# A change to a kernel

A Trainium2 kernel in raw Bass. Each change is traced through the code before it is run; then its result is given, and at the end why.

## The inputs

From the reference program:

~~~python
D_MODEL = 1024
BATCH = 1
SEQ = 2048
DEPTH = 1
D_MIX = D_MODEL
HG_HEADS = 4
HG_DK = 128
HG_DV = 128
HG_WIDTH = HG_HEADS * HG_DV
HG_CHUNK = 64
AT_HEADS = 8
AT_HEAD_DIM = 64
AT_WIDTH = AT_HEADS * AT_HEAD_DIM
DILATED_PATTERNS = ((128, 1), (512, 4), (2048, 16))
ATT_BLOCK = 128
ROPE_THETA = 10000.0
NORM_EPS = 1e-6
IN_SPLITS = (HG_HEADS * HG_DK, HG_HEADS * HG_DK, HG_WIDTH, HG_WIDTH,
             AT_WIDTH, AT_WIDTH, AT_WIDTH, AT_WIDTH)
IN_COLS = sum(IN_SPLITS)
kernel_name = "hgrn2_dilated_attn_parallel_hybrid"
_drawn_inputs = setup_inputs
def setup_inputs(seed: int = 0) -> dict:
    key = jax.random.key(seed)
    ks = jax.random.split(key, 8)
    x = jax.random.normal(ks[0], (BATCH, SEQ, D_MODEL), jnp.float32)
    norm_w = 1.0 + 0.02 * jax.random.normal(ks[1], (DEPTH, D_MODEL), jnp.float32)
    w_in = jax.random.normal(ks[2], (DEPTH, D_MODEL, IN_COLS), jnp.float32) * D_MODEL ** -0.5
    hgrn_lb_logits = 0.5 * jax.random.normal(ks[3], (DEPTH + 1, HG_HEADS * HG_DK), jnp.float32)
    hg_norm_w = 1.0 + 0.02 * jax.random.normal(ks[4], (DEPTH, HG_HEADS * HG_DV), jnp.float32)
    w_out = jax.random.normal(ks[5], (DEPTH, D_MIX, D_MODEL), jnp.float32) * D_MIX ** -0.5
    final_norm_w = 1.0 + 0.02 * jax.random.normal(ks[6], (D_MODEL,), jnp.float32)
    return {"x": x, "norm_w": norm_w, "w_in": w_in, "hgrn_lb_logits": hgrn_lb_logits,
            "hg_norm_w": hg_norm_w, "w_out": w_out, "final_norm_w": final_norm_w}
def setup_inputs(seed=0):
    import zlib
    import numpy as np
    out = dict(_drawn_inputs(seed))
    spreads = {}
    factors = {'norm_w': 4.613, 'hgrn_lb_logits': 2.71, 'hg_norm_w': 7.514, 'final_norm_w': 2.738}
    for name, (base, spread) in spreads.items():
        noise = np.random.default_rng([zlib.crc32(name.encode()), seed]).standard_normal(out[name].shape)
        drawn = base * np.exp(spread * noise) if base else spread * noise
        out[name] = __import__('jax').numpy.asarray(drawn.astype(out[name].dtype))
    for name, factor in factors.items():
        out[name] = (out[name] * factor).astype(out[name].dtype)
    return out
~~~

## The kernel

This version passes the check below. Parts that the changes do not touch are left out, as marked.

~~~python
import itertools
from contextlib import ExitStack
import numpy as np
import concourse.bass as bass
from concourse import mybir
F32 = mybir.dt.float32
F32R = mybir.dt.float32r
I32 = mybir.dt.int32
ALU = mybir.AluOpType
ACT = mybir.ActivationFunctionType
P = 128
SEQ, D = 2048, 1024
KT_N = D // P
TILES = SEQ // P
HG_UNITS, AT_UNITS = 4, 4
DENSE = HG_UNITS
AT_BLOCKS = AT_UNITS * 4
AT_TILES = AT_UNITS * 16
HG_PIECES = 4 * (2 * HG_UNITS + 3)
GC = 256
PIECES = 4
X_SLOTS = 4
Q_SLOTS = 3
NEAR_SLOTS = 3
FAR_SLOTS = 6
AT_SLOTS = 3
MX_SLOTS = 4
BLOCKS = 4
BT = SEQ // BLOCKS
CH = BT // P
HD = 64
EPS = 1e-6
PARTS = 8
LEVELS = 5
MASKED = -1e30
ONE = 1
HG_STEPS = ([("P", 0), ("K", 0), ("L", 0), ("P", 1)] + [("T", t) for t in range(5)]
# ... lines 38 to 41 left out
SPLIT_AT = {"prologue": (1, 4, 7, 10), "hgrn": (8, 10, 11, 13)}
def tiles_before(kind, b):
    return sum(k == "T" for k, _ in HG_STEPS[:HG_STEPS.index((kind, b))])
def odd_before(kind, b):
    return tiles_before(kind, b) // 2 * 2
def blocks_before(kind, tile):
    return sum(k == kind for k, _ in HG_STEPS[:HG_STEPS.index(("T", tile))])
def filler_parts():
    groups = []
    for n in range(AT_BLOCKS):
        if n + 1 < AT_BLOCKS:
            groups += [("A", n + 1), ("B", n + 1)]
        groups.append(("Z", n))
    return [(kind, n, part) for kind, n in groups for part in range(PARTS)]
def filler_bank(kind, n):
    if n == 0 and kind != "Z":
        return 0 if kind == "A" else 7
    index = 3 * n + {"A": -1, "B": 0, "Z": 4}[kind]
    return 7 if index % 2 else 0
def far_slot(tile, kk):
    n = tile // CH
    full, g = n // BLOCKS, n % BLOCKS
    return full * CH * 10 + CH * (g * (g + 1) // 2) + (tile % CH) * (g + 1) + kk
def far_runs(tile):
    runs, kk, many = [], 0, tile // CH % BLOCKS + 1
    while kk < many:
        run = min(many - kk, FAR_SLOTS - far_slot(tile, kk) % FAR_SLOTS)
        runs.append((kk, run))
        kk += run
    return runs
def far_loads(tile):
    return sum(len(far_runs(z)) for z in range(tile % 2, tile + 1, 2))
def build(nc, x, w_groups, w_units, w_out, norm_w, gate_g, lb_logits, final_w, rope, near_mask, far_mask, tri_masks, out):
    vg_dram = nc.dram_tensor("values_gates", (HG_UNITS, SEQ, GC), F32, kind="Internal").ap()
    v_dram = nc.dram_tensor("values", (2, SEQ, GC), F32, kind="Internal").ap()
    mixed_dram = nc.dram_tensor("mixed", (SEQ, D // 2), F32, kind="Internal").ap()
    at_dram = nc.dram_tensor("attended", (D // 2, SEQ), F32, kind="Internal").ap()
    wt_dram = nc.dram_tensor("mix_weights", (AT_BLOCKS, 2, 2, BT), F32, kind="Internal").ap()
    stat_dram = nc.dram_tensor("far_stats", (AT_BLOCKS, BT * 4), F32, kind="Internal").ap()
    with ExitStack() as ctx:
        BASE = 1152
        def at(name, start, shape, dt=F32):
            return nc.alloc_sbuf_tensor_at(name, [P] + list(shape), dt, offset=BASE + 4 * start)
        def sem(name):
            return ctx.enter_context(nc.semaphore(name))
        bank = [ctx.enter_context(nc.psum_tensor(f"bank{i}", [P, 512], F32)) for i in range(8)]
        U_HI, U_LO, W_AT, STAGE, IDENT, SG, VG, ROOM_AT, NW = 0, 16384, 32768, 40960, 41984, 42112, 42368, 42880, 57040
        ROOM = NW - ROOM_AT
        u_hi = at("u_hi", U_HI, [KT_N, SEQ], F32R)
        u_lo = at("u_lo", U_LO, [KT_N, SEQ], F32R)
        w_hi = [at(f"w_hi{s}", W_AT + 4096 * s, [KT_N, GC], F32R) for s in range(2)]
        w_lo = [at(f"w_lo{s}", W_AT + 4096 * s + 2048, [KT_N, GC], F32R) for s in range(2)]
        stage = [at(f"stage{s}", STAGE + 512 * s, [2, GC]) for s in range(2)]
        ident = at("ident", IDENT, [P])
        vg_tile = [at(f"vg_tile{s}", VG + GC * s, [GC]) for s in range(2)]
        sg_tile = [at(f"sg_tile{s}", SG + P * s, [P]) for s in range(2)]
        nw = at("nw", NW, [KT_N])
        room = at("room", ROOM_AT, [ROOM])
        class Room:
            def __init__(self):
                self.at = 0
            def take(self, *shape):
                n = int(np.prod(shape))
                a = room[:, self.at:self.at + n]
                self.at += n
                assert self.at <= ROOM, self.at
                if len(shape) == 2:
                    a = a.rearrange("p (a b) -> p a b", a=shape[0])
                elif len(shape) == 3:
                    a = a.rearrange("p (a b c) -> p a b c", a=shape[0], b=shape[1])
                return a
# ... lines 113 to 131 left out
        p.at = r.at - 2 * CH * GC - 2 * CH
        xt = [p.take(D) for _ in range(2)]
        p2 = Room()
        p2.at = (3 * P + 2 * HG_UNITS + 2 + 3 * HG_UNITS + 16 + (HG_UNITS + 1) * P + P)
        xn = [p2.take(D) for _ in range(2)]
        xsq = p2.take(D)
        un = [p2.take(KT_N, P) for _ in range(2)]
# ... lines 139 to 147 left out
        def take(name, shape, dt=F32):
            where = spot[0]
            spot[0] += int(np.prod(shape))
            assert spot[0] <= NW, spot[0]
            return at(name, where, shape, dt), where
# ... lines 153 to 176 left out
        def late(name, shape, dt=F32):
            where = [next(strips) for _ in range(int(np.prod(shape)) // 512)]
            assert where[-1] - where[0] < D
            return at(name, where[0], shape, dt)
# ... lines 181 to 189 left out
        def gate_of(n):
            return last_gate[:, :] if n == AT_BLOCKS - 1 else gate[:, :]
        def y_bank(t, half):
            return ((bank[0], bank[7]) if t == 0 or t % 2 else (bank[3], bank[6]))[half]
        def turn_bank(t):
            return (bank[0], bank[7])[t] if t < 2 else bank[1 + t % 2]
# ... lines 196 to 199 left out
        un_done, uhi_done, ulo_done = sem("un_done"), sem("uhi_done"), sem("ulo_done")
        w_landed0, w_landed1, hi_done = sem("w_landed0"), sem("w_landed1"), sem("hi_done")
        lo_done, vz_ready, sig_done = sem("lo_done"), sem("vz_ready"), sem("sig_done")
# ... lines 203 to 227 left out
        weighed, sin_done, k_first, k_second = sem("weighed"), sem("sin_done"), sem("k_first"), sem("k_second")
        wo_landed = [sem(f"wo_landed{s}") for s in range(8)]
        wo_hi_done, wo_lo_pool, wo_lo_dve = sem("wo_hi_done"), sem("wo_lo_pool"), sem("wo_lo_dve")
        fw_landed, mT_mm, mhi_done = sem("fw_landed"), sem("mT_mm"), sem("mhi_done")
        mlo_done, y_ready, hsum_done = sem("mlo_done"), sem("y_ready"), sem("hsum_done")
        hsq_done, frs_done, fin_done = sem("hsq_done"), sem("frs_done"), sem("fin_done")
        fin_stored = [sem("fin_stored0"), sem("fin_stored1")]
        xr_landed = [sem(f"xr_landed{i}") for i in range(MX_SLOTS)]
        mx_landed = [sem(f"mx_landed{i}") for i in range(MX_SLOTS)]
        at_landed = [sem(f"at_landed{i}") for i in range(AT_SLOTS)]
        x_landed = [x_landed0, x_landed1, sem("x_landed2"), sem("x_landed3")]
        w_landed = [w_landed0, w_landed1]
        vg_stored = [vg_stored0, vg_stored1]
        vg_loaded = [vg_loaded0, vg_loaded1]
        out_stored = [out_stored0, out_stored1]
        fill = filler_parts()
        AHEAD = 12
        def fillers(tile, first, many):
            at_ = AHEAD + 6 * tile + first
            return fill[at_:at_ + many]
        def dst_of(piece):
            if piece < HG_PIECES:
                n, i = divmod(piece, 4)
                s = n % 2 if n <= 2 * HG_UNITS + 1 else 0
                return w_hi[s][:, 2 * i:2 * i + 2, :], w_lo[s][:, 2 * i:2 * i + 2, :], stage[piece % 2][:, :, :]
            if piece < HG_PIECES + 2:
                kind, half = 2, piece - HG_PIECES
            else:
                kind, half = divmod((piece - HG_PIECES - 2) % 6, 2)
            st_ = stage[piece % 2][:, :, :].rearrange("p a b -> p (a b)").rearrange("p (k c) -> p k c", k=4)
            rows = slice(4 * half, 4 * half + 4)
            if kind == 2:
                return z_hi[:, rows, :], z_lo[:, rows, :], st_
            cols = slice(P * kind, P * kind + P)
            return w_hi[1][:, rows, cols], w_lo[1][:, rows, cols], st_
        def gather_keys(queue, n, heads=(0, 1)):
            cols = slice((n % BLOCKS) * BT, (n % BLOCKS + 1) * BT)
            for h in heads:
                for z in range(2):
                    queue.dma_start(ks[h][64 * z:64 * z + 64, cols].bitcast(F32),
                                    turned[z][64 + 32 * h:96 + 32 * h, :, :].bitcast(F32)).then_inc(ks_landed, 16)
        def vz_bank(t, beside):
            return {"prologue": (bank[7], bank[0]), "hgrn": (bank[7], bank[4]), "dense": (bank[1], bank[2])}[beside][t % 2]
        def unit_pieces(v):
            first = HG_PIECES + 2 + 6 * (v - 1)
            return range(first, first + 6)
        ctx.enter_context(nc.allow_non_contiguous_dma(reason="strips of 512 bytes and more"))
        block = ctx.enter_context(nc.Block())
        @block.sync
        def _(sp):
            def after(semaphore, value):
                sp.wait_ge(semaphore, value)
                if not isinstance(value, int):
                    sp.sem_inc(passed_sp, 1)
            def load_piece(n, i):
                if not (isinstance(n, int) and 4 * n + i < 2):
                    after(lo_done, n * 4 + (i - 1))
                sp.dma_start(stage[i % 2][:, :, :],
                             w_groups[bass.ds(n, 1), :, 2 * i:2 * i + 2, :].rearrange("a p k c -> (a p) k c"))\
                    .then_inc(w_landed[i % 2], 16)
            def phase1_store(U, t, values=False):
                if values:
                    after(sig_done, U * 16 + (t + 1))
                    sp.dma_start(v_dram[U - HG_UNITS, t * P:(t + 1) * P, :], vg_tile[t % 2][:, :]).then_inc(vg_stored[t % 2], 16)
                    return
                after(gated, U * 16 + (t + 1))
                sp.dma_start(vg_dram[bass.ds(U, 1), t * P:(t + 1) * P, :].rearrange("a t c -> (a t) c"),
                             vg_tile[t % 2][:, :]).then_inc(vg_stored[t % 2], 16)
            for counted in (q_read, f_read, kt_read, st_ready, out_done0, out_done1, lev_ready, kt_mm,
                            u_mm, osq_done, rs_done, fk_ready, o_mm, out_stored0, out_stored1):
                sp.sem_inc(counted, ONE)
            sp.dma_start(nw[:, :], norm_w).then_inc(const_ready, 16)
            def load_x(t):
                sp.dma_start(xt[t % X_SLOTS], x[t * P:(t + 1) * P, :]).then_inc(x_landed[t % X_SLOTS], 16)
            load_x(0)
            load_piece(0, 0)
            load_x(1)
            load_piece(0, 1)
            sp.dma_start(lb_in, lb_logits).then_inc(lb_landed, 16)
            sp.dma_start(g_all, gate_g).then_inc(g_landed, 16)
            load_x(2)
            load_piece(0, 2)
            load_x(3)
            load_piece(0, 3)
            sp.dma_start(tri, tri_masks).then_inc(tri_landed, 16)
            for step in range(TILES + 5):
                if step >= 5:
                    phase1_store(0, step - 5)
                if step - 3 in SPLIT_AT["prologue"]:
                    load_piece(1, SPLIT_AT["prologue"].index(step - 3))
                if step + X_SLOTS < TILES:
                    after(xn_done, step + 1)
                    load_x(step + X_SLOTS)
            def hg_unit(u, last):
                def load_vg(b):
                    if b == 0:
                        after(vg_stored[0], u * 128 + 128)
                        after(vg_stored[1], u * 128 + 128)
                    after(out_stored[b % 2], u * 32 + (16 * (b // 2) + ONE))
                    src = vg_dram[bass.ds(u, 1), b * BT:(b + 1) * BT, :]
                    sp.dma_start(vg_blk[b % 2], src.rearrange("a (c t) n -> (a t) c n", c=CH))\
                        .then_inc(vg_loaded[b % 2], 16)
# ... lines 330 to 355 left out
            def load_mixed(t):
                sp.dma_start(mx[t % MX_SLOTS][:, :], mixed_dram[t * P:(t + 1) * P, :]).then_inc(mx_landed[t % MX_SLOTS], 16)
            def load_residual(t):
                sp.dma_start(xr[t % MX_SLOTS][:, :], x[t * P:(t + 1) * P, :]).then_inc(xr_landed[t % MX_SLOTS], 16)
            def load_attended(t):
                sp.dma_start(at_in[t % AT_SLOTS][:, :, :],
                             at_dram.rearrange("(k p) s -> p k s", k=4)[:, :, t * P:(t + 1) * P]).then_inc(at_landed[t % AT_SLOTS], 16)
            def store_output(n):
                v, b = divmod(n, BLOCKS)
                sp.dma_start(at_dram[v * P:(v + 1) * P, b * BT:(b + 1) * BT], wide[:, 0, :]).then_inc(comb_stored, 16)
            def load_table(n):
                sp.dma_start(tab[:, :, :], rope[n % BLOCKS]).then_inc(tab_landed, 16)
            def load_unit_piece(piece):
                v, rest = (0, 4 + piece - HG_PIECES) if piece < HG_PIECES + 2 else divmod(piece - HG_PIECES + 4, 6)
                after(lo_done, piece - 1)
                sp.dma_start(stage[piece % 2][:, :, :].rearrange("p a b -> p (a b)"), w_units[v, rest]).then_inc(w_landed[piece % 2], 16)
            def load_near(T):
                v, t = divmod(T, TILES)
                src = v_dram[v // 2, t * P:(t + 1) * P, (v % 2) * P:(v % 2 + 1) * P]
                sp.dma_start(near_v[:, T % NEAR_SLOTS, :], src.rearrange("(m c) n -> c m n", c=CH))\
                    .then_inc(nv_landed[T % NEAR_SLOTS], 16)
            def load_far(T):
                v, t = divmod(T, TILES)
                for kk, many in far_runs(T):
                    z = far_slot(T, kk) % FAR_SLOTS
                    src = v_dram[v // 2, kk * BT:(kk + many) * BT, (v % 2) * P:(v % 2 + 1) * P]
                    sp.dma_start(far_v[:, z:z + many, :], src.rearrange("(k m c) n -> c m k n", c=CH, m=P)[T % CH])\
                        .then_inc(fv_landed[T % 2], 16)
            def gather_queries(n, h):
                for z in range(2):
                    src = turned[z][32 * h:32 * h + 32, :, :].bitcast(F32).rearrange("p a b -> p (a b)")
                    sp.dma_start(qd[(2 * n + h) % Q_SLOTS][64 * z:64 * z + 64, :, :].bitcast(F32).rearrange("p a b -> p (a b)"),
                                 src[:, None, :].to_broadcast([32, 2, 2 * BT])).then_inc(qd_landed[h], 16)
# ... lines 389 to 412 left out
            def load_far_stats(n):
                after(stat_stored, 16 * (n + 1))
                if n >= 2:
                    after(wts_ready, n - 1)
                sp.dma_start(st_farn[n % 2][:, :, :],
                             stat_dram[n].rearrange("(c t w) -> t c w", c=CH, w=4)).then_inc(stat_landed, 16)
            def store_weights(n):
                after(wt_read, n + 1)
                sp.dma_start(wt_dram[n].rearrange("f h (c t) -> (f h c) t", c=CH), wide[0:16, 0, 0:P]).then_inc(wt_stored, 16)
            def widen_weights(n):
                after(wt_stored, 16 * (n + 1))
                for h in range(2):
                    sp.dma_start(wide[HD * h:HD * h + HD, :, :], wt_dram[n, :, h, :][None, :, :].to_broadcast([HD, 2, BT]))\
                        .then_inc(wide_landed, 16)
            def load_out_weights(j):
                after(z_ready, AT_BLOCKS - 3 + j // 4)
                rows = slice(2 * (j % 4), 2 * (j % 4) + 2)
                sp.dma_start(wo_raw[j // 4][:, rows, :], w_out[j // 4, :, rows, :]).then_inc(wo_landed[j], 16)
# ... lines 431 to 508 left out
                    store_weights(AT_BLOCKS - 1)
                    widen_weights(AT_BLOCKS - 1)
                if t == AT_SLOTS + 5:
                    after(comb_done, AT_BLOCKS)
                    store_output(AT_BLOCKS - 1)
            for t in range(TILES - MX_SLOTS, TILES):
                after(fin_done, t + 1)
                sp.dma_start(out[t * P:(t + 1) * P, :], hh[t % 2][:, :]).then_inc(fin_stored[t % 2], 16)
            after(fin_stored[0], TILES // 2 * 16)
            after(fin_stored[1], TILES // 2 * 16)
        @block.tensor
        def _(pe):
            def split_matmuls(dst, lhs_hi, lhs_lo, rhs_hi, rhs_lo, tiles=range(KT_N)):
                for k in tiles:
                    nc.tensor.matmul(dst, lhs_hi(k), rhs_hi(k), start=(k == 0), stop=False)
                    nc.tensor.matmul(dst, lhs_hi(k), rhs_lo(k), start=False, stop=False)
                    last = nc.tensor.matmul(dst, lhs_lo(k), rhs_hi(k), start=False, stop=(k == KT_N - 1))
                return last
            def phase1_tile(U, t, beside):
                if t == 0:
                    pe.wait_ge(lo_done, U * 8 + 4)
                if t >= 2:
                    pe.wait_ge(sig_done, U * 16 + (t - 1))
                if beside == "hgrn" and t % 2:
                    pe.wait_ge(kt_read, U * 4 + (blocks_before("M", t) - BLOCKS + ONE))
                sl = slice(t * P, (t + 1) * P)
                last = split_matmuls(vz_bank(t, beside)[:, 0:GC],
                                     lambda k: u_hi[:, k, sl], lambda k: u_lo[:, k, sl],
                                     lambda k: w_hi[0][:, k, :], lambda k: w_lo[0][:, k, :])
                last.then_inc(vz_ready, 1)
            pe.wait_ge(const_ready, 16 + 1)
            pe.sem_inc(lev_mm, LEVELS)
            def x_transposes(t):
                pe.wait_ge(xn_done, t + 1)
                if t >= 2:
                    pe.wait_ge(un_done, t - 1)
                for k in range(KT_N):
                    last = nc.tensor.transpose(bank[1 + 2 * (t % 2) + k // 4][:, (k % 4) * P:(k % 4 + 1) * P],
                                               xn[t % 2][:, k * P:(k + 1) * P], ident[:, :])
                last.then_inc(xT_done, 1)
            x_transposes(0)
            x_transposes(1)
            for t in range(TILES):
                if t + 2 < TILES:
                    x_transposes(t + 2)
                pe.wait_ge(ulo_done, t + 1)
                phase1_tile(0, t, "prologue")
            level_ops = [(base_k, base_q), (lev8, lev8), (lev16, lev16), (lev32, lev32), (lev64, lev64)]
            def hg_unit(u):
                for kind, b in HG_STEPS:
                    if kind == "P":
                        if b == 0:
                            pe.wait_ge(lo_done, u * 8 + 8)
                            pe.wait_ge(sig_done, u * 16 + 16)
                        sl = slice(b * BT, (b + 1) * BT)
                        pe.wait_ge(q_read, u * 4 + (b + ONE))
                        split_matmuls(bank[0][:, :], lambda k: w_hi[1][:, k, 0:P], lambda k: w_lo[1][:, k, 0:P],
                                      lambda k: u_hi[:, k, sl], lambda k: u_lo[:, k, sl]).then_inc(q_ready, 1)
                        pe.wait_ge(f_read, u * 4 + (b + ONE))
                        last = split_matmuls(bank[1][:, :], lambda k: w_hi[1][:, k, P:GC], lambda k: w_lo[1][:, k, P:GC],
# ... lines 569 to 614 left out
            def filler_matmuls(kind, n, part):
                v, b = divmod(n, BLOCKS)
                bk = bank[filler_bank(kind, n)]
                if part == 0:
                    if kind == "A":
                        pe.wait_ge(lo_done, HG_PIECES - 4 if v == 0 else unit_pieces(v)[2])
                        if n >= 1:
                            pe.wait_ge(a_read, 1)
                        if n >= 2:
                            pe.wait_ge(b_read, n)
                    elif kind == "B":
                        pe.wait_ge(lo_done, HG_PIECES - 4 if v == 0 else unit_pieces(v)[4])
                        if n >= 1:
                            pe.wait_ge(b_read, 1)
                        if n >= 2:
                            pe.wait_ge(z_done, n - 1)
                    else:
                        pe.wait_ge(lo_done, HG_PIECES + 2 if v == 0 else unit_pieces(v)[5] + 1)
                        pe.wait_ge(a_read, min(n + 2, AT_BLOCKS))
                        if n + 1 == AT_BLOCKS:
# ... lines 635 to 648 left out
            def filler(kind, n, part):
                for _ in filler_matmuls(kind, n, part):
                    pass
# ... lines 652 to 674 left out
            def between(T, first, many):
                if T <= AT_TILES - 4:
                    return itertools.chain.from_iterable(filler_matmuls(*f) for f in fillers(T, first, many))
                at_ = 6 * (T - (AT_TILES - 3)) + first - 2
                return itertools.chain.from_iterable(output_matmuls(*f) for f in out_fill[max(at_, 0):at_ + many])
            def run(matmuls):
                for _ in matmuls:
                    pass
# ... lines 683 to 704 left out
            def key_tiles(h, T):
                v, t = divmod(T, TILES)
                own = ks[h][:, :]
                if t == 0:
                    return bass.AP(tensor=own.tensor, offset=own.offset, ap=[own.ap[0], [P, CH], [1, 32]])
                b, j = divmod(t - 1, CH)
                step = 32 if j < CH - 1 else BT - 96
                return bass.AP(tensor=own.tensor, offset=own.offset + b * BT + 32 * j, ap=[own.ap[0], [step, 2], [P, CH], [1, 32]])
            def scores(T, beside):
                n, j = divmod(T, CH)
                v, g = divmod(n, BLOCKS)
# ... lines 716 to 758 left out
            def turn_far1(T):
                g = T // CH % BLOCKS
                pe.wait_ge(e_done, 4 * T + 4)
                pe.wait_ge(pt_near_far1, 2 * T + 1)
                for kk in range(g + 1):
                    last = nc.tensor.transpose(bank[4][:, kk * P:(kk + 1) * P], p_far[:, 1, kk * P:(kk + 1) * P], ident[:, :])
                last.then_inc(pt_mm, 1)
# ... lines 766 to 788 left out
            def turn_weights(n):
                pe.wait_ge(wts_ready, n + 1)
                pe.wait_ge(pt_far0, 4 * (n + 1))
                nc.tensor.matmul(bank[5][0:16, 0:P], w16[:, :, :, :].rearrange("p f h c -> p (f h c)"), ident[:, :],
                                 start=True, stop=True).then_inc(wt_mm, 1)
# ... lines 794 to 812 left out
            weigh(AT_TILES - 1)
            for t in range(1, TILES):
                if t + 1 < TILES:
                    mixed_transposes(t + 1)
                if t == 3:
                    turn_weights(AT_BLOCKS - 1)
                for half in range(1 if t == 1 else 0, 2):
                    for k in range(KT_N):
                        run(output_matmuls(t, half, k))
        @block.scalar
        def _(act):
            def split_hi(n, i, slot):
                act.wait_ge(w_landed[i % 2], n * 32 + 16 * (i // 2 + 1))
                nc.scalar.copy(w_hi[slot][:, 2 * i:2 * i + 2, :], stage[i % 2][:, :, :]).then_inc(hi_done, 1)
            def split_unit_hi(piece):
                hi, _, raw = dst_of(piece)
                act.wait_ge(w_landed[piece % 2], 16 * (piece // 2 + 1))
                nc.scalar.copy(hi, raw).then_inc(hi_done, 1)
            def phase1_tile(U, t, beside):
                vz = vz_bank(t, beside)
                act.wait_ge(vz_ready, U * 16 + (t + 1))
                if not (isinstance(U, int) and U == 0 and t < 2):
                    act.wait_ge(vg_stored[t % 2], U * 128 + 16 * (t // 2))
                if isinstance(U, int) and U >= HG_UNITS:
                    nc.scalar.copy(vg_tile[t % 2][:, :], vz[:, 0:GC]).then_inc(sig_done, 1)
                else:
                    nc.scalar.copy(vg_tile[t % 2][:, :], vz[:, 0:GC])
                    nc.scalar.activation(sg_tile[t % 2][:, :], vz[:, P:GC], ACT.Sigmoid).then_inc(sig_done, 1)
                if t in SPLIT_AT.get(beside, ()):
                    if beside == "hgrn":
                        act.wait_ge(f_ready, U * 4)
                    split_hi(2 * U + 1, SPLIT_AT[beside].index(t), 1)
            for step in range(TILES + 4):
                if step < TILES:
                    act.wait_ge(x_landed[step % X_SLOTS], 16 * (step // X_SLOTS + 1))
                    if step >= 1:
                        act.wait_ge(xsq_done, step)
                    nc.scalar.activation(xsq, xt[step % X_SLOTS], ACT.Square,
                                         accum_out=ss[:, step:step + 1]).then_inc(xsq_done, 1)
                t = step - 2
                if 0 <= t < TILES:
                    act.wait_ge(un_done, t + 1)
                    nc.scalar.copy(u_hi[:, :, t * P:(t + 1) * P], un[t % 2]).then_inc(uhi_done, 1)
                if step < 3:
                    for i in ((0,), (1, 2), (3,))[step]:
                        split_hi(0, i, 0)
                if step == 3:
                    act.wait_ge(lb_step, 2)
                    nc.scalar.activation(lb_in, lb_in, ACT.Exp).then_inc(lb_step, 1)
                if step >= 4:
                    phase1_tile(0, step - 4, "prologue")
            def hg_unit(u):
                for kind, b in HG_STEPS:
                    if kind == "P":
                        if b == 0:
# ... lines 868 to 882 left out
                    elif kind == "M":
                        act.wait_ge(kt_mm, u * 4 + (b + 1 + ONE))
                        act.wait_ge(u_mm, u * 4 + (b + ONE))
                        nc.scalar.copy(k_tok.rearrange("p c k -> p (c k)"), bank[4][:, :]).then_inc(kt_read, 1)
                    elif kind == "O":
                        act.wait_ge(o_mm, u * 4 + (b + 1 + ONE))
# ... lines 889 to 899 left out
            def queries_keys_hi(n):
                act.wait_ge(roped, n + 1)
                act.wait_ge(k_second, n + 1)
                nc.scalar.copy(turned[0][:, 0, :], r1[:, :])
                nc.scalar.copy(turned[1][:, 0, :], t3[:, :]).then_inc(qk_hi, 1)
            act.wait_ge(vz_ready, (DENSE + 1) * 16)
            for i in range(4):
# ... lines 907 to 914 left out
            def exps(T, far):
                n, j = divmod(T, CH)
                g = n % BLOCKS
                lo = P if T % TILES == 0 else 0
                for h in range(2):
                    act.wait_ge(s_taken, 4 * T + 2 * far + h + 1)
                    buf = p_far[:, h, 0:P * (g + 1)] if far else p_near[:, h, lo:]
                    stt = (st_far if far else st_near)[n % 2]
                    nc.scalar.activation(buf, buf, ACT.Exp, scale=-1.0, bias=stt[:, j, h:h + 1],
                                         accum_out=stt[:, j, 2 + h:3 + h]).then_inc(e_done, 1)
            def take_near(T):
                act.wait_ge(pt_mm, 3 * T + 1)
                act.wait_ge(pv_mm, T)
                if T % TILES == 0:
                    nc.scalar.copy(pT[0][:, 1, :], bank[4][:, P:2 * P])
                    nc.scalar.copy(pT[0][:, 3, :], bank[4][:, 3 * P:4 * P]).then_inc(pt_near_far1, 1)
                else:
                    nc.scalar.copy(pT[0][:, :, :].rearrange("p a b -> p (a b)"), bank[4][:, :]).then_inc(pt_near_far1, 1)
            def take_far1(T):
                g = T // CH % BLOCKS
                act.wait_ge(pt_mm, 3 * T + 3)
                act.wait_ge(pv_mm, T)
                nc.scalar.copy(pT[2][:, 0:g + 1, :].rearrange("p a b -> p (a b)"), bank[4][:, 0:P * (g + 1)]).then_inc(pt_near_far1, 1)
            def take_output(T):
                n, j = divmod(T, CH)
                act.wait_ge(pv_mm, T + 2 if j == 0 else T + 1)
                if T == 0:
                    act.wait_ge(vg_stored[0], (DENSE + 2) * 128)
                    act.wait_ge(vg_stored[1], (DENSE + 2) * 128)
                act.wait_ge(weighed, 2 * n)
                half = 2 * P * (T % 2)
                nc.scalar.copy(o_nf[:, :, j * P:(j + 1) * P], bank[6][:, half:half + 2 * P].rearrange("p (f t) -> p f t", f=2)).then_inc(o_read, 1)
            def exp_differences(n):
                act.wait_ge(diff_done, n + 1)
                nc.scalar.activation(ea[:, :, :], ea[:, :, :], ACT.Exp)
                nc.scalar.activation(eb[:, :, :], eb[:, :, :], ACT.Exp).then_inc(exp_comb, 1)
            def out_weights_hi(j):
                act.wait_ge(wo_landed[j], 16)
                rows = slice(2 * (j % 4), 2 * (j % 4) + 2)
                nc.scalar.copy(wo_hi[j // 4][:, rows, :], wo_raw[j // 4][:, rows, :]).then_inc(wo_hi_done, 1)
            def mixed_hi(t):
                act.wait_ge(at_landed[t % AT_SLOTS], 16 * (t // AT_SLOTS + 1))
                if t >= 2:
                    act.wait_ge(y_ready, 2 * (t - 1))
                nc.scalar.copy(mT_hi[t % 2][:, 4:8, :], at_in[t % AT_SLOTS][:, :, :])
                act.wait_ge(mT_mm, t + 1)
                nc.scalar.copy(mT_hi[t % 2][:, 0:4, :].rearrange("p a b -> p (a b)"), turn_bank(t)[:, :]).then_inc(mhi_done, 1)
            for T in range(AT_TILES + 1):
                n, i = divmod(T, CH)
# ... lines 964 to 1004 left out
                if t == 3:
                    exp_differences(AT_BLOCKS - 1)
                if t < TILES:
                    mixed_hi(t)
                act.wait_ge(hsum_done, 2 * (t - 1))
                if t >= 3:
                    act.wait_ge(hsq_done, t - 2)
                nc.scalar.activation(hsq[:, :], hh[t % 2][:, :], ACT.Square, accum_out=ms_f[:, t - 2:t - 1]).then_inc(hsq_done, 1)
        @block.gpsimd
        def _(pool):
            def split_lo(n, i, slot):
                pool.wait_ge(hi_done, n * 4 + (i + 1))
                nc.gpsimd.tensor_tensor(w_lo[slot][:, 2 * i:2 * i + 2, :], stage[i % 2][:, :, :],
                                        w_hi[slot][:, 2 * i:2 * i + 2, :].bitcast(F32), ALU.subtract)\
                    .then_inc(lo_done, 1)
            def split_unit_lo(piece):
                hi, lo, raw = dst_of(piece)
                pool.wait_ge(hi_done, piece + 1)
                nc.gpsimd.tensor_tensor(lo, raw, hi.bitcast(F32), ALU.subtract).then_inc(lo_done, 1)
            def phase1_tile(U, t, beside):
                z = vg_tile[t % 2][:, P:GC]
                if not (isinstance(U, int) and U >= HG_UNITS):
                    pool.wait_ge(sig_done, U * 16 + (t + 1))
                    nc.gpsimd.tensor_tensor(z, z, sg_tile[t % 2][:, :], ALU.mult).then_inc(gate_done, 1)
                    pool.wait_ge(gate_done, U * 16 + (t + 1))
                    nc.gpsimd.tensor_tensor(z, z, g_cur, ALU.mult).then_inc(gated, 1)
                if t in SPLIT_AT[beside]:
                    split_lo(2 * U + 1, SPLIT_AT[beside].index(t), 1)
            nc.gpsimd.memset(ident[:, :], 0.0).then_inc(pool_step, 1)
            nc.gpsimd.memset(half_neg, -0.5).then_inc(pool_step, 1)
            pool.wait_ge(pool_step, 2)
            nc.gpsimd.affine_select(out=ident[:, :], in_=ident[:, :], compare_op=ALU.not_equal, fill=1.0,
                                    base=0, pattern=[[-1, P]], channel_multiplier=1).then_inc(const_ready, 1)
            own = 2
            for step in range(TILES + 4):
# ... lines 1040 to 1050 left out
                if step == 3:
                    pool.wait_ge(g_landed, 16)
                    nc.gpsimd.tensor_copy(g_cur, g_all[:, 0, :]).then_inc(pool_step, 1)
                    own += 1
                if step >= 4:
                    phase1_tile(0, step - 4, "prologue")
            pool.wait_ge(lb_ready, 1)
            def hg_unit(u):
                for kind, b in HG_STEPS:
# ... lines 1060 to 1070 left out
                    elif kind == "K":
                        pool.wait_ge(f_read, u * 4 + (b + 1 + ONE))
                        pool.sem_inc(passed_pool, 1)
                        nc.gpsimd.tensor_scalar(fb, fb, omlb[:, 0:1], lb[:, 0:1], ALU.mult, ALU.add)
                        nc.gpsimd.tensor_scalar(kb, kb, omlb[:, 0:1], None, ALU.mult).then_inc(fk_ready, 1)
                    elif kind == "O":
                        pool.wait_ge(osq_done, u * 4 + (b + 1 + ONE))
# ... lines 1078 to 1081 left out
                        pool.sem_inc(passed_pool, 1)
                        nc.gpsimd.tensor_scalar(rs_o, ms_o, 1.0 / P, EPS, ALU.mult, ALU.add).then_inc(rs_half, 1)
                        pool.wait_ge(rs_half, u * 4 + (b + 1))
                        nc.gpsimd.tensor_tensor(rs_o, rs_o, half_neg[:, 0:CH], ALU.pow).then_inc(rs_done, 1)
                    elif kind == "T":
                        phase1_tile(u + 1, b, "hgrn")
# ... lines 1088 to 1092 left out
            def classes(ap):
                return ap.rearrange("p (m c) -> p c m", c=CH)
            def keys_first(n, pieces):
                pool.wait_ge(lo_done, pieces)
                if n == AT_BLOCKS - 1:
                    pool.wait_ge(wo_lo_pool, 2)
                if n >= 3:
                    pool.wait_ge(comb_done, n - 2)
                pool.wait_ge(sin_done, n + 1)
                nc.gpsimd.tensor_tensor(r1[64:128, :].rearrange("p (c m) -> p c m", c=CH), classes(t1[64:128, :]), classes(t3[64:128, :]),
                                        ALU.subtract).then_inc(k_first, 1)
            def keys_second(n):
                pool.wait_ge(b_read, n + 1)
                pool.wait_ge(k_first, n + 1)
                nc.gpsimd.tensor_tensor(t3[64:128, :].rearrange("p (c m) -> p c m", c=CH), classes(t1[64:128, :]), classes(t2[64:128, :]),
                                        ALU.add).then_inc(k_second, 1)
                pool.wait_ge(k_second, n + 1)
            def combine(n):
                pool.wait_ge(wide_landed, 32 * (n + 1))
                pool.wait_ge(o_read, 4 * (n + 1))
                nc.gpsimd.tensor_tensor(wide[:, 0, :], wide[:, 0, :], o_nf[:, 0, :], ALU.mult).then_inc(weighed, 1)
                far = wide[:, 1, :].rearrange("p (m c) -> p m c", c=CH)
                nc.gpsimd.tensor_tensor(far, far, o_nf[:, 1, :].rearrange("p (c m) -> p m c", c=CH), ALU.mult).then_inc(weighed, 1)
                pool.wait_ge(weighed, 2 * n + 2)
                nc.gpsimd.tensor_tensor(wide[:, 0, :], wide[:, 0, :], wide[:, 1, :], ALU.add).then_inc(comb_added, 1)
                pool.wait_ge(z_done, n + 1)
                pool.wait_ge(comb_added, n + 1)
                nc.gpsimd.tensor_tensor(wide[:, 0, :], wide[:, 0, :], gate_of(n), ALU.mult).then_inc(comb_done, 1)
            keys_first(0, HG_PIECES)
            keys_second(0)
# ... lines 1123 to 1125 left out
            def out_weights_lo(j):
                pool.wait_ge(wo_hi_done, j + 1)
                rows = slice(2 * (j % 4), 2 * (j % 4) + 2)
                nc.gpsimd.tensor_tensor(wo_lo[j // 4][:, rows, :], wo_raw[j // 4][:, rows, :], wo_hi[j // 4][:, rows, :].bitcast(F32),
                                        ALU.subtract).then_inc(wo_lo_pool, 1)
            for T in range(AT_TILES + 1):
# ... lines 1132 to 1146 left out
                if AT_TILES - 11 <= T < AT_TILES - 3 and T % 2:
                    out_weights_lo(T - (AT_TILES - 11))
            nc.gpsimd.memset(o_half[:, :], -0.5).then_inc(pool_step, 1)
            own += 1
            for t in range(TILES):
                pool.wait_ge(hsq_done, t + 1)
                nc.gpsimd.tensor_scalar(ms_f[:, t:t + 1], ms_f[:, t:t + 1], 1.0 / D, EPS, ALU.mult, ALU.add).then_inc(pool_step, 1)
                own += 1
                pool.wait_ge(pool_step, own)
                nc.gpsimd.tensor_tensor(rs_f[:, t:t + 1], ms_f[:, t:t + 1], o_half[:, :], ALU.pow).then_inc(frs_done, 1)
                if t == 3:
                    combine(AT_BLOCKS - 1)
        @block.vector
        def _(dve):
            count = [0]
            def tick(ins):
                count[0] += 1
                ins.then_inc(dve_step, 1)
                return count[0]
            def settle(upto=None):
                dve.wait_ge(dve_step, upto or count[0])
            def restart():
                settle()
                dve.sem_clear(dve_step)
                count[0] = 0
            def tt(dst, a_, b_, op=ALU.mult):
                return nc.vector.tensor_tensor(dst, a_, b_, op)
            dve.wait_ge(const_ready, 17)
            for step in range(TILES + 2):
                t = step - 1
                if 0 <= t < TILES:
# ... lines 1178 to 1180 left out
                    for q in range(2):
                        last = tt(un[t % 2][:, 4 * q:4 * q + 4, :],
                                  bank[1 + 2 * (t % 2) + q][:, :].rearrange("p (k t) -> p k t", k=4),
                                  nw[:, 4 * q:4 * q + 4, None].to_broadcast([P, 4, P]))
                    last.then_inc(un_done, 1)
                if step < TILES:
                    dve.wait_ge(rstd_done, step + 1)
# ... lines 1188 to 1192 left out
                if t >= 0:
                    dve.wait_ge(uhi_done, t + 1)
                    tt(u_lo[:, :, t * P:(t + 1) * P], un[t % 2], u_hi[:, :, t * P:(t + 1) * P].bitcast(F32),
                       ALU.subtract).then_inc(ulo_done, 1)
# ... lines 1197 to 1218 left out
            def halves(ap, h):
                v_ = ap.rearrange("p (n s h) -> p n s h", s=2, h=h)
                return v_[:, :, 0, :], v_[:, :, 1, :]
            def bc(t_ap, side, h):
                v_ = t_ap.rearrange("p (n s) -> p n s", s=2)[:, :, side]
                return v_[:, :, None].to_broadcast([P, v_.shape[1], h])
# ... lines 1225 to 1347 left out
            def classes(ap):
                return ap.rearrange("p (m c) -> p c m", c=CH)
            def rope_a(n):
                dve.wait_ge(a_ready, n + 1)
                dve.wait_ge(tab_landed, 16 * (n + 1))
                if n >= 1:
                    dve.wait_ge(ks_landed, 64 * n)
                    dve.wait_ge(qd_landed[0], 32 * n)
                    dve.wait_ge(qd_landed[1], 32 * n)
                bk = bank[filler_bank("A", n)][:, :]
                settle()
                tick(tt(t1[:, :], bk, tab[:, 0, :]))
                last = tt(t2[:, :], bk, tab[:, 1, :])
                last.then_inc(a_read, 1)
            def rope_first(n):
                dve.wait_ge(b_ready, n + 1)
                dve.wait_ge(a_read, n + 1)
                bk = bank[filler_bank("B", n)][:, :]
                tt(t3[:, :], bk, tab[:, 1, :]).then_inc(sin_done, 1)
                dve.wait_ge(sin_done, n + 1)
                tick(tt(r1[0:64, :], t1[0:64, :], t3[0:64, :], ALU.subtract))
            def rope_second(n):
                bk = bank[filler_bank("B", n)][:, :]
                dve.wait_ge(k_first, n + 1)
                settle()
                tt(t1[:, :], bk, tab[:, 0, :]).then_inc(b_read, 1)
                dve.wait_ge(b_read, n + 1)
                tt(t3[0:64, :], t1[0:64, :], t2[0:64, :], ALU.add).then_inc(roped, 1)
            def queries_keys_lo(n):
                dve.wait_ge(qk_hi, n + 1)
                tt(turned[0][:, 1, :], r1[:, :], turned[0][:, 0, :].bitcast(F32), ALU.subtract)
                tt(turned[1][:, 1, :], t3[:, :], turned[1][:, 0, :].bitcast(F32), ALU.subtract).then_inc(qk_lo, 1)
# ... lines 1380 to 1394 left out
            def take_far0(T):
                g = T // CH % BLOCKS
                dve.wait_ge(pt_mm, 3 * T + 2)
                dve.wait_ge(pv_mm, T)
                nc.vector.tensor_copy(pT[1][:, 0:g + 1, :].rearrange("p a b -> p (a b)"), bank[5][:, 0:P * (g + 1)]).then_inc(pt_far0, 1)
            def differences(n):
                near, far = st_near[n % 2], st_farn[n % 2]
                dve.wait_ge(stat_landed, 16 * (n + 1))
                if n >= 1:
                    dve.wait_ge(wt_mm, n)
                settle()
                tick(tt(top[:, :, :], near[:, :, 0:2], far[:, :, 0:2], ALU.min))
                settle()
                tick(tt(ea[:, :, :], top[:, :, :], near[:, :, 0:2], ALU.subtract))
                tt(eb[:, :, :], top[:, :, :], far[:, :, 0:2], ALU.subtract).then_inc(diff_done, 1)
# ... lines 1410 to 1423 left out
            def take_weights(n):
                dve.wait_ge(wt_mm, n + 1)
                if n >= 1:
                    dve.wait_ge(comb_stored, 16 * n)
                nc.vector.tensor_copy(wide[0:16, 0, 0:P], bank[5][0:16, 0:P]).then_inc(wt_read, 1)
            def out_weights_lo(j):
                dve.wait_ge(wo_hi_done, j + 1)
                rows = slice(2 * (j % 4), 2 * (j % 4) + 2)
                tt(wo_lo[j // 4][:, rows, :], wo_raw[j // 4][:, rows, :], wo_hi[j // 4][:, rows, :].bitcast(F32), ALU.subtract)\
                    .then_inc(wo_lo_dve, 1)
            def mixed_lo(t):
                dve.wait_ge(mhi_done, t + 1)
                tt(mT_lo[t % 2][:, 4:8, :], at_in[t % AT_SLOTS][:, :, :], mT_hi[t % 2][:, 4:8, :].bitcast(F32), ALU.subtract)
                tt(mT_lo[t % 2][:, 0:4, :].rearrange("p a b -> p (a b)"), turn_bank(t)[:, :],
                   mT_hi[t % 2][:, 0:4, :].rearrange("p a b -> p (a b)").bitcast(F32), ALU.subtract).then_inc(mlo_done, 1)
            def residual(z, q):
                dve.wait_ge(y_ready, 2 * z + q + 1)
                dve.wait_ge(xr_landed[z % MX_SLOTS], 16 * (z // MX_SLOTS + 1))
                if z >= 2:
                    dve.wait_ge(fin_stored[z % 2], 16 * (z // 2))
                cols = slice(512 * q, 512 * q + 512)
                tt(hh[z % 2][:, cols], y_bank(z, q)[:, :], xr[z % MX_SLOTS][:, cols], ALU.add).then_inc(hsum_done, 1)
# ... lines 1446 to 1517 left out
    step = qi + (CH - 1) * P - np.arange(BT)[None, :]
# ... lines 1519 to 1527 left out
def kernel(x, norm_w, w_in, hgrn_lb_logits, hg_norm_w, w_out, final_norm_w):
    import concourse.bacc as bacc
    from concourse.bass_utils import run_bass_kernel_spmd
    def tiles_of(w):
        return w.reshape(KT_N, P, GC).transpose(1, 0, 2)
# ... lines 1533 to 1562 left out
    args = [nc.dram_tensor(k, a.shape, mybir.dt.from_np(a.dtype), kind="ExternalInput").ap() for k, a in arrays.items()]
    out = nc.dram_tensor("out_0", (SEQ, D), F32, kind="ExternalOutput").ap()
# ... lines 1565 to 1568 left out
~~~

## The check

Each version is built for the chip and then run in the instruction-level simulator with its race detector on. The run must end, and the outputs must be finite and agree with the reference within bounds. A version can fail by a data race, a semaphore race, a deadlock, NaN or inf, wrong values, a read of memory that it has not written, or a refusal by the build. The simulator fills memory that was never written with NaN and refuses most reads of bytes that still belong to an earlier tile. The race detector takes semaphore waits and drains, with what follows from them, as order. Queue order serves between TensorE's matmuls and transposes, except in the row-tile case below; on another engine it does not order a compute instruction's write after an earlier compute instruction's read, whatever the distance. It also counts as data races, when nothing orders them, two engines on one PSUM bank and 32-partition quadrant, reads included; two matmuls from different row tiles of one tiling mode into one bank and quadrant; and two Pool instructions in which different Q7 cores both read or both write the same 16 partitions, the cores being counted from each operand's start partition. A wait on an engine's compute instruction covers its earlier compute instructions. Most reads of SBUF or PSUM bytes last written under another tensor's name are refused, padding included.

## Change 1, to the kernel above

~~~diff
--- before.py
+++ after.py
@@ -91,6 +91,7 @@
         u_lo = at("u_lo", U_LO, [KT_N, SEQ], F32R)
         w_hi = [at(f"w_hi{s}", W_AT + 4096 * s, [KT_N, GC], F32R) for s in range(2)]
         w_lo = [at(f"w_lo{s}", W_AT + 4096 * s + 2048, [KT_N, GC], F32R) for s in range(2)]
+        w_raw = at("w_raw", W_AT + 4096 + 2048, [KT_N, GC])
         stage = [at(f"stage{s}", STAGE + 512 * s, [2, GC]) for s in range(2)]
         ident = at("ident", IDENT, [P])
         vg_tile = [at(f"vg_tile{s}", VG + GC * s, [GC]) for s in range(2)]
@@ -237,6 +238,7 @@
         at_landed = [sem(f"at_landed{i}") for i in range(AT_SLOTS)]
         x_landed = [x_landed0, x_landed1, sem("x_landed2"), sem("x_landed3")]
         w_landed = [w_landed0, w_landed1]
+        w_first = [sem("w_first2"), sem("w_first3")]
         vg_stored = [vg_stored0, vg_stored1]
         vg_loaded = [vg_loaded0, vg_loaded1]
         out_stored = [out_stored0, out_stored1]
@@ -266,6 +268,8 @@
                 for z in range(2):
                     queue.dma_start(ks[h][64 * z:64 * z + 64, cols].bitcast(F32),
                                     turned[z][64 + 32 * h:96 + 32 * h, :, :].bitcast(F32)).then_inc(ks_landed, 16)
+        def first_raw(i):
+            return stage[i][:, :, :] if i < 2 else w_raw[:, 2 * (i - 2):2 * (i - 2) + 2, :]
         def vz_bank(t, beside):
             return {"prologue": (bank[7], bank[0]), "hgrn": (bank[7], bank[4]), "dense": (bank[1], bank[2])}[beside][t % 2]
         def unit_pieces(v):
@@ -303,12 +307,12 @@
             load_piece(0, 0)
             load_x(1)
             load_piece(0, 1)
+            for i in (2, 3):
+                sp.dma_start(first_raw(i), w_groups[0, :, 2 * i:2 * i + 2, :]).then_inc(w_first[i - 2], 16)
+            load_x(2)
+            load_x(3)
             sp.dma_start(lb_in, lb_logits).then_inc(lb_landed, 16)
             sp.dma_start(g_all, gate_g).then_inc(g_landed, 16)
-            load_x(2)
-            load_piece(0, 2)
-            load_x(3)
-            load_piece(0, 3)
             sp.dma_start(tri, tri_masks).then_inc(tri_landed, 16)
             for step in range(TILES + 5):
                 if step >= 5:
@@ -518,14 +522,16 @@
             after(fin_stored[1], TILES // 2 * 16)
         @block.tensor
         def _(pe):
-            def split_matmuls(dst, lhs_hi, lhs_lo, rhs_hi, rhs_lo, tiles=range(KT_N)):
-                for k in tiles:
+            def split_matmuls(dst, lhs_hi, lhs_lo, rhs_hi, rhs_lo, by_piece=False):
+                for k in range(KT_N):
+                    if by_piece and k % 2 == 0:
+                        pe.wait_ge(lo_done, k // 2 + 1)
                     nc.tensor.matmul(dst, lhs_hi(k), rhs_hi(k), start=(k == 0), stop=False)
                     nc.tensor.matmul(dst, lhs_hi(k), rhs_lo(k), start=False, stop=False)
                     last = nc.tensor.matmul(dst, lhs_lo(k), rhs_hi(k), start=False, stop=(k == KT_N - 1))
                 return last
             def phase1_tile(U, t, beside):
-                if t == 0:
+                if t == 0 and beside != "prologue":
                     pe.wait_ge(lo_done, U * 8 + 4)
                 if t >= 2:
                     pe.wait_ge(sig_done, U * 16 + (t - 1))
@@ -534,7 +540,8 @@
                 sl = slice(t * P, (t + 1) * P)
                 last = split_matmuls(vz_bank(t, beside)[:, 0:GC],
                                      lambda k: u_hi[:, k, sl], lambda k: u_lo[:, k, sl],
-                                     lambda k: w_hi[0][:, k, :], lambda k: w_lo[0][:, k, :])
+                                     lambda k: w_hi[0][:, k, :], lambda k: w_lo[0][:, k, :],
+                                     by_piece=beside == "prologue" and t == 0)
                 last.then_inc(vz_ready, 1)
             pe.wait_ge(const_ready, 16 + 1)
             pe.sem_inc(lev_mm, LEVELS)
@@ -549,7 +556,9 @@
             x_transposes(0)
             x_transposes(1)
             for t in range(TILES):
-                if t + 2 < TILES:
+                if t == 1:
+                    x_transposes(2)
+                if 1 <= t < TILES - 2:
                     x_transposes(t + 2)
                 pe.wait_ge(ulo_done, t + 1)
                 phase1_tile(0, t, "prologue")
@@ -822,11 +831,17 @@
         @block.scalar
         def _(act):
             def split_hi(n, i, slot):
-                act.wait_ge(w_landed[i % 2], n * 32 + 16 * (i // 2 + 1))
-                nc.scalar.copy(w_hi[slot][:, 2 * i:2 * i + 2, :], stage[i % 2][:, :, :]).then_inc(hi_done, 1)
+                if not (isinstance(n, int) and n == 0):
+                    act.wait_ge(w_landed[i % 2], n * 32 + 16 * (i // 2))
+                elif i < 2:
+                    act.wait_ge(w_landed[i], 16)
+                else:
+                    act.wait_ge(w_first[i - 2], 16)
+                raw = first_raw(i) if isinstance(n, int) and n == 0 else stage[i % 2][:, :, :]
+                nc.scalar.copy(w_hi[slot][:, 2 * i:2 * i + 2, :], raw).then_inc(hi_done, 1)
             def split_unit_hi(piece):
                 hi, _, raw = dst_of(piece)
-                act.wait_ge(w_landed[piece % 2], 16 * (piece // 2 + 1))
+                act.wait_ge(w_landed[piece % 2], 16 * (piece // 2))
                 nc.scalar.copy(hi, raw).then_inc(hi_done, 1)
             def phase1_tile(U, t, beside):
                 vz = vz_bank(t, beside)
@@ -843,16 +858,16 @@
                         act.wait_ge(f_ready, U * 4)
                     split_hi(2 * U + 1, SPLIT_AT[beside].index(t), 1)
             for step in range(TILES + 4):
+                t = step - 2
+                if 0 <= t < TILES:
+                    act.wait_ge(un_done, t + 1)
+                    nc.scalar.copy(u_hi[:, :, t * P:(t + 1) * P], un[t % 2]).then_inc(uhi_done, 1)
                 if step < TILES:
                     act.wait_ge(x_landed[step % X_SLOTS], 16 * (step // X_SLOTS + 1))
                     if step >= 1:
                         act.wait_ge(xsq_done, step)
                     nc.scalar.activation(xsq, xt[step % X_SLOTS], ACT.Square,
                                          accum_out=ss[:, step:step + 1]).then_inc(xsq_done, 1)
-                t = step - 2
-                if 0 <= t < TILES:
-                    act.wait_ge(un_done, t + 1)
-                    nc.scalar.copy(u_hi[:, :, t * P:(t + 1) * P], un[t % 2]).then_inc(uhi_done, 1)
                 if step < 3:
                     for i in ((0,), (1, 2), (3,))[step]:
                         split_hi(0, i, 0)
@@ -1014,7 +1029,8 @@
         def _(pool):
             def split_lo(n, i, slot):
                 pool.wait_ge(hi_done, n * 4 + (i + 1))
-                nc.gpsimd.tensor_tensor(w_lo[slot][:, 2 * i:2 * i + 2, :], stage[i % 2][:, :, :],
+                raw = first_raw(i) if isinstance(n, int) and n == 0 else stage[i % 2][:, :, :]
+                nc.gpsimd.tensor_tensor(w_lo[slot][:, 2 * i:2 * i + 2, :], raw,
                                         w_hi[slot][:, 2 * i:2 * i + 2, :].bitcast(F32), ALU.subtract)\
                     .then_inc(lo_done, 1)
             def split_unit_lo(piece):
~~~

### Trace

1. The hunks, in order.
 - New tensor `w_raw` at `W_AT + 4096 + 2048`, F32 [8, 256].
 - Semaphores `w_first2` and `w_first3`.
 - `first_raw(i)`: stage for pieces 0 and 1, `w_raw` rows 0:2 and 2:4 for pieces 2 and 3.
 - SP: pieces 2 and 3 of group 0 load into `w_raw` without waits; `load_x(2)` and `load_x(3)` move before the lb and gate loads.
 - PE: `by_piece` waits on `lo_done` inside tile 0 of the prologue; the wait for 4 is dropped there.
 - PE: `x_transposes(2)` moves from trip 0 to trip 1.
 - ACT: `split_hi` and `split_unit_hi` wait for 16 less on `w_landed`; group 0 has its own waits.
 - ACT: the `u_hi` copy moves before the square.
 - Pool: `split_lo` reads `first_raw(i)` for group 0.

2. Placement of `w_raw`. It starts at word 32768+6144 = 38912 and takes 2048 words, to 40960 = `STAGE`. `w_lo[1]` starts at `W_AT + 4096*1 + 2048`, the same word, so the two alias exactly and no room is added. Only rows 0:4 of `w_raw` are used. In the old code `split_lo(1, 0, 1)` already writes `w_lo[1]` at prologue tile 1, while x slots and `un` are still cycling, so a prologue buffer of that life cannot sit there.

3. Does anything read `w_raw` unwritten, or under another name? The DMA writes `first_raw(2)`, then ACT waits `w_first[0]` >= 16 and copies, incrementing `hi_done`. Pool waits `hi_done` >= 3 before its subtract. Piece 3 uses `w_first[1]` and `hi_done` >= 4. Each semaphore has one DMA, and 16 means that all data landed. Both readers use the name `w_raw`. Shapes: source `w_groups[0, :, 4:6, :]` is [128, 2, 256], as is the destination. SBUF F32 operands are legal on ACT and Pool.

4. Does Pool's later write of `w_lo[1]` race with the reads of `w_raw`? Queue order on Pool does not count for write after read.
 - Rows 0:2 are rewritten by `split_lo(1, 0, 1)`, which waits `hi_done` >= 5. The fifth increment is `split_hi(1, 0, 1)`, which waits `w_landed[0]` >= 32.
 - That count needs `load_piece(1, 0)`, which waits `after(lo_done, 3)`. The third `lo_done` is Pool's read of piece 2, from rows 0:2, and Pool followed ACT's read through `hi_done`.
 - Rows 2:4 are rewritten by `split_lo(1, 1, 1)`: `hi_done` >= 6, `w_landed[1]` >= 32, `load_piece(1, 1)` after `lo_done` 4, which is the read of piece 3. Closed by that chain in both cases.
 - PE first reads `w_lo[1]` in unit work, after `lo_done` >= `u * 8 + 8`, when all four pieces were rewritten under that name.

5. Counts on `w_landed`. Group 0 now adds 16 to each semaphore instead of 32.
 - Group 1: i=0 arrives as 32, formula 1*32+0 = 32; i=1 gives 32 on the other; i=2 and i=3 give 48.
 - Group 2, i=0: earlier total 48, the next is 64; the formula gives 64.
 - Units: `HG_PIECES` = 44; the first 44 pieces now leave 16*21 = 336 on each semaphore, so piece 44 brings 352 = 16*(44//2). Correct, and the last pieces keep the same offset.
 - Register forms such as `n * 32 + 0` match the existing `U * 128 + 16 * (t // 2)` at t=0. Group 0 is called with an integer, so the test for it works; a register group takes the stage branch, and no other printed group is 0.

6. Reuse of stage. `load_piece(1, 0)` overwrites stage[0], last read for piece 0 (`lo_done` 1); it waits for 3. `load_piece(1, 1)` overwrites stage[1], read for piece 1; it waits for 4. `load_piece(1, 2)` waits for 5, which covers piece 4. At `load_piece(1, 0)` the first load of `w_landed[0]` has landed, so two loads do not mix on that semaphore.

7. Earlier x loads. Slots 2 and 3 are written for the first time by tiles 2 and 3; the waits removed with `load_piece(0, 2)` and `load_piece(0, 3)` guarded stage, which these pieces no longer use. The lb, gate and tri loads keep their own semaphores.

8. PE by piece. For k = 0, 2, 4, 6 the waits are `lo_done` >= 1, 2, 3, 4. Piece i holds rows 2i and 2i+1, so k = 0..1 needs piece 0, and k = 6..7 needs piece 3. Pool's increment follows ACT's hi write through `hi_done`, so both operands are covered. Tile 1 onward follows the wait for 4 on the same queue. Accumulation still starts at k == 0 only, in bank 7 columns 0:256.

9. Transposes. Trip 1 runs `x_transposes(2)` and `x_transposes(3)`; trip 2 runs 4; trip 13 runs 15; trips 14 and 15 none. All 16 are issued once, in order, so `xT_done` counts keep their meaning. Banks: tile 2 takes banks 1 and 2 after `un_done` >= 1; tile 3 takes 3 and 4 after `un_done` >= 2. Tiles of phase 1 use 7 and 0, so there is no bank overlap.

10. Could the two moves deadlock together?
 - PE trip 0 needs `ulo_done` 1 and `lo_done` 4. `ulo_done` 1 needs `uhi_done` 1, from ACT step 2, which needs `un_done` 1, from DVE step 1, which needs tile 0's transposes, issued before the loop. The splits end at ACT step 2 and need only landed loads. Nothing here needs tile 2's transposes.
 - ACT step 4 waits `un_done` >= 3, needing `x_transposes(2)`, after PE tile 0: reachable. It needs `xn_done` 3, from DVE step 2 and the square of ACT step 2.
 - `x_transposes(3)` needs `xn_done` 4: DVE step 3, whose `un(2)` uses tile 2's transposes, issued just before, and the square of ACT step 3, which waits only `un_done` 2.
 - Middle, s=9: ACT waits `un_done` >= 8 before square 9. DVE step 8 makes it from transposes of tile 7, which need `xn_done` 8 from DVE step 7 and square 7. No dependence on square 9.
 - End: ACT step 17 copies tile 15 and has no square. The Pool statistic and split lines of the prologue are left out, so their placement is not shown; the dependences above use only increments that the called helpers make.

11. Moved ACT copy. It still waits `un_done` and writes fresh `u_hi` columns; the square still waits `xsq_done` >= step before rewriting `xsq`. They share no bytes in the printed code, and DVE's wait on `uhi_done` is unchanged. No new hazard.

12. Weighing. The riskiest new access is Pool's write of `w_lo[1]` over the raw pieces; `after(lo_done, n * 4 + (i - 1))` in `load_piece`, giving 3 and 4, closes it through `w_landed` and `hi_done`. Counts, names and order hold, and no cycle was found. What remains is the left-out Pool and DVE prologue lines. The forecast is a pass.

Verdict before the run: it passes the check (chance of passing: 87 in 100).

### Result

The version passed the check. It also gave the right result on a Trainium2 chip.

## Why change 1 passed

A near version failed with a semaphore race:

~~~text
SemaphoreRace: Activation (I-9177) waits for semaphore $115 w_landed0 >= 16, which can be met by SP (I-147) (incremented it to 16) and also by SP (I-150) (incremented it to 32): on hardware the wait may pass after either.
~~~

From that version to this one:

~~~diff
--- before.py
+++ after.py
@@ -239,4 +239,5 @@
         x_landed = [x_landed0, x_landed1, sem("x_landed2"), sem("x_landed3")]
         w_landed = [w_landed0, w_landed1]
+        w_first = [sem("w_first2"), sem("w_first3")]
         vg_stored = [vg_stored0, vg_stored1]
         vg_loaded = [vg_loaded0, vg_loaded1]
@@ -308,5 +309,5 @@
             load_piece(0, 1)
             for i in (2, 3):
-                sp.dma_start(first_raw(i), w_groups[0, :, 2 * i:2 * i + 2, :]).then_inc(w_landed[i % 2], 16)
+                sp.dma_start(first_raw(i), w_groups[0, :, 2 * i:2 * i + 2, :]).then_inc(w_first[i - 2], 16)
             load_x(2)
             load_x(3)
@@ -831,10 +832,15 @@
         def _(act):
             def split_hi(n, i, slot):
-                act.wait_ge(w_landed[i % 2], n * 32 + 16 * (i // 2 + 1))
+                if not (isinstance(n, int) and n == 0):
+                    act.wait_ge(w_landed[i % 2], n * 32 + 16 * (i // 2))
+                elif i < 2:
+                    act.wait_ge(w_landed[i], 16)
+                else:
+                    act.wait_ge(w_first[i - 2], 16)
                 raw = first_raw(i) if isinstance(n, int) and n == 0 else stage[i % 2][:, :, :]
                 nc.scalar.copy(w_hi[slot][:, 2 * i:2 * i + 2, :], raw).then_inc(hi_done, 1)
             def split_unit_hi(piece):
                 hi, _, raw = dst_of(piece)
-                act.wait_ge(w_landed[piece % 2], 16 * (piece // 2 + 1))
+                act.wait_ge(w_landed[piece % 2], 16 * (piece // 2))
                 nc.scalar.copy(hi, raw).then_inc(hi_done, 1)
             def phase1_tile(U, t, beside):
~~~

The easiest break is the semaphore that announces the four loads of group 0. Pieces 2 and 3 are now issued straight after `load_piece(0, 0)` and `load_piece(0, 1)` with no wait. If they shared `w_landed`, two unordered DMAs would count on one semaphore.

The near version did that with `.then_inc(w_landed[i % 2], 16)`. Its message says the wait `w_landed0 >= 16` can be met by SP I-147 or by I-150, likely `load_piece(0, 0)` and the `first_raw(2)` load. The Trainium skill (DMA: Bandwidth & Descriptors) explains the danger: early engine completions of a second DMA can fill the count before the first has landed.

Here `w_first[i - 2]` carries one DMA each, and ACT waits `w_first[i - 2]` >= 16. Each `w_landed` then has one group-0 load, so later waits drop by 16: group 1 waits 32 for i = 0 and 48 for i = 2, and piece 44 waits 352.

From group 1 on, `after(lo_done, n * 4 + (i - 1))` keeps loads on one semaphore apart. Values 3 and 4 also mean Pool has read `w_raw` rows 0:2 and 2:4 before `load_piece(1, 0)` and `load_piece(1, 1)` start, so rewriting `w_lo[1]` over those bytes is ordered.

The trace in hindsight. The forecast was right. Steps 3 to 6 decided it: one DMA per `w_first`, the 16-less counts, and the `lo_done` chain over `w_raw`.

Step 10 is false twice. "which waits only `un_done` 2": the square of ACT step 3 also waits `x_landed[3]` >= 16 and `xsq_done` >= 3. "use only increments that the called helpers make": `xn_done` is incremented on left-out lines, so its placing at DVE steps 2, 3 and 7 was inferred.

Step 4's claim about later PE reads of `w_lo[1]` also rests partly on left-out `hg_unit` and filler lines. The pass settles both doubts for the simulator: no deadlock from the moved transposes and ACT copy, and no stale read. The separate chip run gave the right result.

To carry over. When loads are issued earlier by dropping a wait, check that no two of them can be in flight on one semaphore while a wait there counts only one of them. If they get their own, recount every later wait on the old one.
